# A change to a kernel

A Trainium2 kernel in raw Bass. Each change is traced through the code before it is run; then its result is given, and at the end why.

## The inputs

From the reference program:

~~~python
D_MODEL = 1024
BATCH = 1
SEQ = 128
DEPTH = 2
DEC_BATCH = 1
DEC_SEQ = 512
PAST_LEN = 128
GRID_W = 64
D_SSM = 1024
HEAD_DIM_SSM = 64
N_HEADS_SSM = D_SSM // HEAD_DIM_SSM
N_GROUPS_SSM = 4
D_STATE = 128
D_CONV = 5
SSD_CHUNK = 128
CONV_DIM = D_SSM + 2 * N_GROUPS_SSM * D_STATE
D_GMLP = 1024
N_GROUPS_GMLP = 8
GMLP_GROUP_DIM = D_GMLP // N_GROUPS_GMLP
GMLP_CHUNK = 128
IN_SIZES = (CONV_DIM, D_SSM, 2 * N_HEADS_SSM, D_GMLP, D_GMLP, D_GMLP, D_MODEL, D_MODEL)
D_IN = CONV_DIM + D_SSM + 2 * N_HEADS_SSM + 3 * D_GMLP + 2 * D_MODEL
EPS = 1e-6
kernel_name = 'hybrid_ssd_gmlp_diffusion_step'
_drawn_inputs = setup_inputs
def setup_inputs(seed: int = 0) -> dict:
    key = jax.random.key(seed)
    ks = jax.random.split(key, 24)
    nrm = jax.random.normal
    f32 = jnp.float32
    dt_lo = CONV_DIM + D_SSM
    dt_hi = dt_lo + 2 * N_HEADS_SSM
    w_in = nrm(ks[5], (DEPTH, D_MODEL, D_IN), f32) * D_MODEL ** -0.5
    w_in = w_in.at[:, :, dt_lo:dt_hi].multiply(0.1)
    dt_init = jnp.exp(jax.random.uniform(ks[8], (DEPTH, 2, N_HEADS_SSM), f32,
                                         np.log(1e-3), np.log(1e-1)))
    dt_bias = dt_init + jnp.log(-jnp.expm1(-dt_init))
    return {
        'x_prompt': nrm(ks[0], (BATCH, SEQ, D_MODEL), f32),
        'x_sample': nrm(ks[1], (DEC_BATCH, DEC_SEQ, D_MODEL), f32),
        'state_ssm': 0.5 * nrm(ks[2], (DEC_BATCH, DEPTH, 2, N_HEADS_SSM, HEAD_DIM_SSM, D_STATE), f32),
        'c': nrm(ks[3], (DEC_BATCH, D_MODEL), f32),
        'c_ctx': nrm(ks[4], (D_MODEL,), f32),
        'w_ada': nrm(ks[6], (DEPTH, D_MODEL, 3 * D_MODEL), f32) * 0.5 * D_MODEL ** -0.5,
        'b_ada': 0.01 * nrm(ks[7], (DEPTH, 3 * D_MODEL), f32),
        'norm_w': 1.0 + 0.1 * nrm(ks[9], (DEPTH, D_MODEL), f32),
        'w_in': w_in,
        'conv_w': nrm(ks[10], (DEPTH, D_CONV, CONV_DIM), f32) * D_CONV ** -0.5,
        'conv_b': 0.01 * nrm(ks[11], (DEPTH, CONV_DIM), f32),
        'dt_bias': dt_bias,
        'a_log': jnp.log(jax.random.uniform(ks[12], (DEPTH, 2, N_HEADS_SSM), f32, 1.0, 16.0)),
        'd_skip': 1.0 + 0.1 * nrm(ks[13], (DEPTH, N_HEADS_SSM), f32),
        'ssm_norm_w': 1.0 + 0.1 * nrm(ks[14], (DEPTH, D_SSM), f32),
        'w_out_m': nrm(ks[15], (DEPTH, D_SSM, D_MODEL), f32) * D_SSM ** -0.5,
        'sgu_ln_w': 1.0 + 0.1 * nrm(ks[16], (DEPTH, D_GMLP), f32),
        'sgu_ln_b': 0.1 * nrm(ks[17], (DEPTH, D_GMLP), f32),
        'w_sp': nrm(ks[18], (DEPTH, N_GROUPS_GMLP, GMLP_CHUNK, GMLP_CHUNK), f32) * GMLP_CHUNK ** -0.5,
        'b_sp': 1.0 + 0.1 * nrm(ks[19], (DEPTH, N_GROUPS_GMLP, GMLP_CHUNK), f32),
        'w_out_g': nrm(ks[20], (DEPTH, D_GMLP, D_MODEL), f32) * D_GMLP ** -0.5,
        'w_out': nrm(ks[21], (DEPTH, D_MODEL, D_MODEL), f32) * D_MODEL ** -0.5,
        'final_norm_w': 1.0 + 0.1 * nrm(ks[22], (D_MODEL,), f32),
    }
def setup_inputs(seed=0):
    import zlib
    import numpy as np
    out = dict(_drawn_inputs(seed))
    spreads = {}
    factors = {'conv_b': 2.886,
     'd_skip': 12.576,
     'sgu_ln_w': 5.518,
     'sgu_ln_b': 4.897,
     'b_sp': 5.325,
     'ssm_norm_w': 2.768}
    for name, (base, spread) in spreads.items():
        noise = np.random.default_rng([zlib.crc32(name.encode()), seed]).standard_normal(out[name].shape)
        drawn = base * np.exp(spread * noise) if base else spread * noise
        out[name] = __import__('jax').numpy.asarray(drawn.astype(out[name].dtype))
    for name, factor in factors.items():
        out[name] = (out[name] * factor).astype(out[name].dtype)
    return out
~~~

## The kernel

This version passes the check below. Parts that the changes do not touch are left out, as marked.

~~~python
from contextlib import ExitStack
import concourse.bass as bass
from concourse import mybir
P = 128
DEPTH, DM = 2, 1024
KC = DM // P
CTX, LAT = 128, 512
TOK = CTX + LAT
HALF = TOK // 2
GW, GH = 64, LAT // 64
NCH = TOK // P
NH, HD, NG = 16, 64, 4
HPG = NH // NG
GC = HPG * HD
# ... lines 15 to 19 left out
PITCH = (RAW + 7) // 8 * 8
NCONV = 16
EPS = 1e-6
N_TILES = 1 + NCONV + 8 + 16 + 8 + 32 + 8
T_CONV, T_V, T_UZ, T_ZM, T_S5, T_OUT = 1, 17, 25, 41, 49, 81
F32 = mybir.dt.float32
F32R = mybir.dt.float32r
ALU = mybir.AluOpType
ACT = mybir.ActivationFunctionType
AXX = mybir.AxisListType.X
# ... lines 30 to 41 stand in the diff
    return [x for _, x in sorted(out)]
class Chain:
    def __init__(self, eng, sem):
        self.eng, self.sem, self.n = eng, sem, 0
    def mark(self, ins):
        ins.then_inc(self.sem, 1)
        self.n += 1
        return self.n
    def wait(self, n=None):
        self.eng.wait_ge(self.sem, self.n if n is None else n)
# ... lines 52 to 54 left out
def build(nc, xT, wts, wada, cT, bada, normw, finalw, ssmw, convw, dtb, alog, dskip, lnw, lnb,
# ... lines 56 to 71 left out
    h_hi = new("h_hi", [P, KC, TOK], F32R)
    h_lo = new("h_lo", [P, KC, TOK], F32R)
    w_st = new("w_st", [P, 2, KC * P])
    w_hi = new("w_hi", [P, 2, KC * P], F32R)
    w_lo = new("w_lo", [P, 2, KC * P], F32R)
    r_v = region(ACTB)
    v_tok = place("v_tok", [P, NCH, DM], r_v)
# ... lines 79 to 86 left out
    x_tok = place("x_tok", [P, NCH, DM], r_x)
# ... lines 88 to 96 left out
    xo = place("xo", [P, 2, PITCH], r_t + 20 * PITCH)
# ... lines 98 to 110 left out
    c_buf = [place(f"c_buf{i}", [P, TOK], r_c + i * TOK * 4) for i in range(5)]
# ... lines 112 to 130 left out
    ident = new("ident", [P, P])
# ... lines 132 to 147 left out
    rv = new("rv", [P, NCH, 1])
    rst = new("rst", [P, 2, NCH])
# ... lines 150 to 153 left out
    X = [ctx.enter_context(nc.psum_tensor(f"X{i}", [P, 512], F32)) for i in range(4)]
    def sem(name):
        return ctx.enter_context(nc.semaphore(name))
    w_landed = [sem("w_landed0"), sem("w_landed1")]
    w_split, tile_done, w_go = sem("w_split"), sem("tile_done"), sem("w_go")
    acc_free = [sem("acc_free0"), sem("acc_free1")]
    consts_in, consts_made, x_in = sem("consts_in"), sem("consts_made"), sem("x_in")
    x_stored, out_done, wsp_in = sem("x_stored"), sem("out_done"), sem("wsp_in")
    st_in, st_stored = sem("st_in"), sem("st_stored")
    ada_in = [sem("ada_in0"), sem("ada_in1")]
    ada_used, ada_mm = sem("ada_used"), sem("ada_mm")
    pre_in = [sem(f"pre_in{i}") for i in range(2 * NF)]
    row_mm, row_out, job_read = sem("row_mm"), sem("row_out"), sem("job_read")
    c_in, ct_ready, sc_ready = sem("c_in"), sem("ct_ready"), sem("sc_ready")
    sq_ready, sq_used, ssq_ready, stat_ready = sem("sq_ready"), sem("sq_used"), sem("ssq_ready"), sem("stat_ready")
    root_ready, rstd_ready, rbc_ready = sem("root_ready"), sem("rstd_ready"), sem("rbc_ready")
    hpre_ready, hhi_ready, h_ready = sem("hpre_ready"), sem("hhi_ready"), sem("h_ready")
    dte_arg, dte_ready = sem("dte_arg"), sem("dte_ready")
    dtu_ready, dtl_ready, dta_ready = sem("dtu_ready"), sem("dtl_ready"), sem("dta_ready")
    tmT_ready, tm_ready, cum_mm = sem("tmT_ready"), sem("tm_ready"), sem("cum_mm")
    cum_stored, cum_in = sem("cum_stored"), [sem("cum_in0"), sem("cum_in1")]
# ... lines 175 to 180 stand in the diff
    gm_ready, gb_ready = sem("gm_ready"), sem("gb_ready")
    m_ready, y_out, y_ready = sem("m_ready"), sem("y_out"), sem("y_ready")
    zt_ready = sem("zt_ready")
    pbb_mm, pbb_ready, sp_mm, sp_used = sem("pbb_mm"), sem("pbb_ready"), sem("sp_mm"), sem("sp_used")
    ya_ready, yghi_ready, yg_ready = sem("ya_ready"), sem("yghi_ready"), sem("yg_ready")
    yT_mm, y2_ready, ymhi_ready, ym_ready = sem("yT_mm"), sem("y2_ready"), sem("ymhi_ready"), sem("ym_ready")
    ry_ready, gt_ready, mg_ready, mhi_ready, mh_ready = sem("ry_ready"), sem("gt_ready"), sem("mg_ready"), sem("mhi_ready"), sem("mh_ready")
    fin_ready = sem("fin_ready")
    s_act, s_dve, s_pool = sem("s_act"), sem("s_dve"), sem("s_pool")
    def ada_first(n):
        return ada_pre[:, n, :, :] if n < 4 * NF - 1 else ada_st[:, 0, :, :]
    def acc_of(t):
        return acc[t % 2]
    def f(ap):
        return ap.bitcast(F32)
    def chunk_off(c):
        return 0 if c == 0 else LAT0 + P * (c - 1)
# ... lines 198 to 211 stand in the diff
            L, q, hf = JOBS_LATER[n // 4]
            sp.dma_start(ada_st[:, n % 2, :, :], wada[L, q, hf, n % 4, :, :, :]).then_inc(ada_in[n % 2], 16)
        def load_consts():
            for dst, src in ((bada_sb, bada), (normw_sb, normw), (finalw_sb, finalw), (ssmw_sb, ssmw),
                             (convw_sb, convw), (dtb_sb, dtb), (ea, alog), (dskip_sb, dskip), (lnw_sb, lnw)):
                dst = dst[:]
                sp.dma_start(dst, src).then_inc(consts_in, 16)
        sp.dma_start(c_sb[:, :, :], cT).then_inc(c_in, 16)
        for n in range(4 * NF):
            L, q, hf = JOBS_FIRST[n // 4]
            sp.dma_start(ada_first(n), wada[L, q, hf, n % 4, :, :, :]).then_inc(pre_in[n // 2], 16)
            if n == 3:
# ... lines 224 to 244 stand in the diff
        sp.wait_ge(out_done, 16 * KC)
        sp.wait_ge(st_stored, 32 * NG * DEPTH)
        sp.wait_ge(x_stored, 16)
    @block.gpsimd
    def _(pool):
# ... lines 250 to 252 left out
        nc.gpsimd.memset(ident[:, :], 0.0)
# ... lines 254 to 260 left out
        nc.gpsimd.affine_select(out=ident[:, :], in_=ident[:, :], compare_op=ALU.not_equal, fill=1.0,
                                base=0, pattern=[[-1, P]], channel_multiplier=1).then_inc(consts_made, 1)
        def split(slot, landed, done):
            pool.wait_ge(w_landed[slot], landed)
            if done is not None:
                pool.wait_ge(tile_done, done)
                pool.sem_inc(w_go, 1)
            nc.gpsimd.tensor_copy(w_hi[:, slot, :], w_st[:, slot, :]).then_inc(s_pool, 1)
        def split_lo(slot, n):
            pool.wait_ge(s_pool, n)
            nc.gpsimd.tensor_tensor(w_lo[:, slot, :], w_st[:, slot, :], f(w_hi[:, slot, :]),
                                    ALU.subtract).then_inc(w_split, 1)
        base = own.n
        for slot in range(2):
            split(slot, 16, None)
            split_lo(slot, base + slot + 1)
        with pool.Fori(1, DEPTH * N_TILES // 2) as i:
            for slot in range(2):
                split(slot, 16 * i + 16, 2 * i + slot - 1)
                split_lo(slot, 2 * i + (base + slot + 1))
    @block.tensor
    def _(pe):
        mm = nc.tensor.matmul
# ... lines 284 to 290 stand in the diff
                for n, (w, x) in enumerate(((w_hi, hi), (w_lo, hi), (w_hi, lo))):
                    if ready is not None and n != 1:
                        pe.wait_ge(ready[n // 2], 8 * ready[2] + k + 1)
                    for hf in range(2):
                        last = mm(a[:, hf, 0:HALF], w[:, s, cols], x[:, k, hf * HALF:(hf + 1) * HALF],
                                  start=(k == 0 and n == 0), stop=(k == KC - 1 and n == 2))
                if k == KC - 1:
                    last.then_inc(tile_done, 1)
# ... lines 299 to 304 stand in the diff
                pe.wait_ge(job_read, DVE_FIRST)
            for v in range(2):
                for j in range(4):
                    last = nc.tensor.transpose(X[2 + v][:, P * j:P * (j + 1)], ada_acc[n % 2][:, v, P * j:P * (j + 1)],
                                               ident[:, :])
            last.then_inc(ada_mm, 1)
        def first_mm(n):
# ... lines 312 to 315 left out
            for k in range(KC):
                if k % 4 == 0:
                    pe.wait_ge(pre_in[(at + k // 2) // 2], 32)
                last = mm(acc[n % 2][0:2, 0, :], sc[:, 1, k, :], ada_first(at + k // 2)[:, k % 2, :],
                          start=(k == 0), stop=(k == KC - 1))
            last.then_inc(row_mm, 1)
        def first_tp(n):
# ... lines 323 to 325 left out
            for j in range(4):
                last = nc.tensor.transpose(X[2][:, 0:8].rearrange("p (v j) -> p j v", v=2)[:, j, :],
                                           ada_row[:, n % 2, P * j:P * (j + 1)], ident[0:2, 0:2])
            last.then_inc(ada_mm, 1)
        def stat_mm(n):
            pe.wait_ge(ssq_ready, n + 1)
            for c in range(NCH):
                last = mm(X[0][:, c:c + 1], ssq[:, P * c:P * (c + 1)], ones[:, 0:1], start=True, stop=True)
            last.then_inc(stat_ready, 1)
        def stat_bc(n):
            pe.wait_ge(rstd_ready, n + 1)
            for c in range(NCH):
# ... lines 338 to 348 stand in the diff
            for c in range(NCH):
                last = nc.tensor.transpose(X[2][:, 64 * c:64 * (c + 1)], dta[:, P * c:P * (c + 1)], ident[0:64, 0:64])
            last.then_inc(tmT_ready, 1)
        def dt_cums2(L):
            pe.wait_ge(tm_ready, L + 1)
            mm(X[3][:, 0:80], tri[:, 0, :], tm[:, :, 32:48], start=True, stop=True)
            mm(X[3][:, 80:160], tri[:, 1, :], tm[:, :, 48:64], start=True, stop=True)
            mm(X[3][:, 160:320], ones[:, :], tm[:, :, 32:64], start=True, stop=True).then_inc(cum_mm, 1)
        def dt_cums3(L):
            for d in range(2):
                for c in range(NCH):
                    last = mm(xcols((X[0], X[1]), c)[32 * d:32 * d + NH, :],
                              tm[:, c, 32 + NH * d:32 + NH * (d + 1)], tri[:, d, :], start=True, stop=True)
            last.then_inc(cumT_mm, 1)
        def a_burst(L, a):
            if a > 0:
                c, g = A_UNITS[a - 1]
                n = NU * L + a
                pe.wait_ge(bt_ready, n)
                pe.wait_ge(xw_ready, n)
                if n > 1:
                    pe.wait_ge(s_out, n - 1)
                s = (a - 1) % 2
                cols = slice(0, GC) if c == 1 else slice(GC, 2 * GC) if c == NCH - 1 else slice(0, 2 * GC)
                mm(X[3][:, cols], bt[:, s, :], xw[:, s, :, :, :].rearrange("p d h w -> p (d h w)")[:, cols],
# ... lines 374 to 381 stand in the diff
            base = NU * L
            if b >= 2:
                u = b - 2
                c, g = B_UNITS[u]
                s = u % 2
                pe.wait_ge(m_ready, base + u + 1)
                if u > 0:
# ... lines 389 to 395 stand in the diff
                    last = mm(y, mmat[:, s, h, :], x_tok[:, c, g * GC + h * HD:g * GC + (h + 1) * HD],
                              start=True, stop=True)
                if c > 0:
                    cg = bc[:, 4 + g, off:off + P]
                    cols = slice(g * GC, (g + 1) * GC)
                    for d in range(2):
                        last = mm(X[u % 2][:, d * GC:(d + 1) * GC], cg, states[2 * (c - 1) + d][:, cols],
                                  start=True, stop=True)
                if b >= NU:
                    last.then_inc(fbg_ready, 1)
            if b < NU:
                c, g = B_UNITS[b]
                off = chunk_off(c)
                if b == 0:
                    pe.wait_ge(s_out, NU * (L + 1))
                else:
                    pe.wait_ge(gm_ready, base + b)
                mm(X[2][:, 0:P], bc[:, g, off:off + P], bc[:, 4 + g, off:off + P],
                   start=True, stop=True).then_inc(fbg_ready, 1)
        def pbb_products(L):
            pe.wait_ge(wsp_in, 48 * (L + 1))
            pe.wait_ge(y_ready, NU * (L + 1))
            for g in range(8):
                o = X[2 + g // 4][:, P * (g % 4):P * (g % 4 + 1)]
                mm(o, lnb_sb[:, P * g:P * (g + 1)], wsp_sb[:, g, :], start=True, stop=False)
                last = mm(o, ones[0:1, :], bsp_row[0:1, P * g:P * (g + 1)], start=False, stop=True)
            last.then_inc(pbb_mm, 1)
        def spatial(L, g):
            if g == 0:
                pe.wait_ge(ln_ready, NCH * (L + 1))
                pe.wait_ge(pbb_ready, 2 * (L + 1))
            else:
                pe.wait_ge(sp_used, 8 * L + g)
            for c in range(NCH):
                last = mm(xcols((X[2], X[3]), c), v_tok[:, c, P * g:P * (g + 1)], wsp_sb[:, g, :],
                          start=True, stop=True)
            last.then_inc(sp_mm, 1)
        def y_transposes(L, j):
            if j == 0:
                pe.wait_ge(y_ready, NU * (L + 1))
            else:
                pe.wait_ge(y2_ready, 8 * L + j)
            for c in range(NCH):
                last = nc.tensor.transpose(xcols((X[0], X[1]), c), x_tok[:, c, P * j:P * (j + 1)], ident[:, :])
# ... lines 440 to 450 left out
        for L in range(DEPTH):
            T0 = L * N_TILES
            if L > 0:
                stat_mm(2 * L)
# ... lines 455 to 470 stand in the diff
                    dt_cums2(L)
# ... lines 472 to 491 stand in the diff
                tile(T0 + T_ZM + j, *h, hooks=hooks)
                y_transposes(L, j)
            for j in range(8):
                t = T0 + T_S5 + 4 * j
                job = 1 + j
                tile(t, *h, hooks=[(3, lambda: spatial(L, 7))] if j == 0 else [])
# ... lines 498 to 508 left out
            for j in range(8):
                tile(T0 + T_OUT + j, *h,
# ... lines 511 to 513 left out
        stat_mm(2 * DEPTH)
        stat_bc(2 * DEPTH)
    @block.scalar
    def _(act):
        own = Chain(act, s_act)
        A = nc.scalar.activation
        def free(t, ins):
            ins.then_inc(acc_free[t % 2], 1)
        def pieces(a, dst_ctx, dst_lat, L, parts=P):
            n0 = (HALF - CTX) // GW
# ... lines 524 to 527 left out
            return [(dst_ctx, a[0:parts, 0, 0:CTX]),
                    (lat[:, 0:n0, :], a[0:parts, 0, CTX:HALF].rearrange("p (r w) -> p r w", w=GW)),
                    (lat[:, n0:GH, :], a[0:parts, 1, 0:HALF].rearrange("p (r w) -> p r w", w=GW))]
        def root(n):
            act.wait_ge(stat_ready, n + 1)
            A(rst[:, 0, :], X[0][:, 0:NCH], ACT.Sqrt, scale=1.0 / DM, bias=eps_sb[:, 0:1]).then_inc(root_ready, 1)
        def warm_root():
            own.link(A(warm[:, :], eps_sb[:, :], ACT.Sqrt))
        def square(n, k, src):
            if k >= 2:
                act.wait_ge(sq_used, 7 * n + k - 1)
# ... lines 539 to 548 stand in the diff
            act.wait_ge(row_mm, n + 1)
            if n >= 2:
                act.wait_ge(ada_mm, n - 1)
            A(ada_row[:, n % 2, :], acc[n % 2][0:2, 0, :], ACT.Copy).then_inc(row_out, 1)
        row_copy(0)
# ... lines 554 to 560 left out
        own.link(A(ea[:, :], ea[:, :], ACT.Exp))
        act.wait_ge(job_read, NF)
        for L in range(DEPTH):
            T0 = L * N_TILES
            if L > 0:
                root(2 * L)
            for k in range(KC):
                act.wait_ge(hpre_ready, 8 * L + k + 1)
                for v, cols in ((0, slice(0, CTX)), (1, slice(CTX, TOK))):
                    last = A(h_hi[:, k, cols], c_buf[k % 4][:, cols], ACT.Identity, bias=mods[:, 3 * L, v, k:k + 1])
                last.then_inc(hhi_ready, 1)
            act.wait_ge(tile_done, T0 + 1)
            for dst, src in pieces(acc_of(T0), c_buf[0][0:32, 0:CTX], c_buf[0][0:32, CTX:TOK], L, 32):
                last = A(dst, src, ACT.Identity, bias=dtb_sb[:, L:L + 1])
            free(T0, last)
            def a_copies(a):
                if a > 0:
                    c, g = A_UNITS[a - 1]
                    n = NU * L + a
                    act.wait_ge(s_mm, n)
                    cols = slice(g * GC, (g + 1) * GC)
                    if c == 0:
                        if g > 0 or L > 0:
                            act.wait_ge(st_stored, 32 * (NG * L + g))
                        A(ctx_st[:, :], X[3][:, :], ACT.Copy).then_inc(s_out, 1)
                        act.wait_ge(s_out, n)
                        for d in range(2):
                            act.dma_start(st_out[L, d, :, cols], ctx_st[:, d * GC:(d + 1) * GC])\
                                .then_inc(st_stored, 16)
                    else:
                        if c < NCH - 1:
                            last = A(states[2 * c][:, cols], X[3][:, 0:GC], ACT.Copy)
                        if c > 1:
                            last = A(states[2 * (c - 2) + 1][:, cols], X[3][:, GC:2 * GC], ACT.Copy)
                        last.then_inc(s_out, 1)
                if a < NU:
                    n = NU * L + a
                    act.wait_ge(bt_mm, n + 1)
                    if a >= 2:
# ... lines 600 to 608 stand in the diff
                        act.wait_ge(x_stored, 16)
                    x_copy(i - 11)
                if i < NCONV:
                    t = T0 + T_CONV + i
                    act.wait_ge(tile_done, t + 1)
                    if i >= 2:
                        act.wait_ge(cv_ready, NCONV * L + i - 1)
# ... lines 616 to 618 left out
                    for dst, src in pieces(acc_of(t), r[:, PAD:PAD + CTX], r[:, PAD + LAT0:PAD + LAT0 + LAT], L):
                        last = A(dst, src, ACT.Copy)
                    free(t, last)
                if i == 0:
                    act.wait_ge(dte_arg, L + 1)
                    A(c_buf[1][0:32, :], c_buf[1][0:32, :], ACT.Exp, scale=-1.0).then_inc(dte_ready, 1)
                    act.wait_ge(dtu_ready, L + 1)
                    A(c_buf[3][0:32, :], c_buf[2][0:32, :], ACT.Ln).then_inc(dtl_ready, 1)
                if i == 3:
                    act.wait_ge(tmT_ready, L + 1)
                    A(tm[:, :, :], X[2][:, 0:NCH * 64].rearrange("p (c r) -> p c r", r=64), ACT.Copy)\
                        .then_inc(tm_ready, 1)
                if i == 7:
                    act.wait_ge(cum_ready, L + 1)
                    for d in range(2):
                        act.dma_start(cum_dram[L, NH * d:NH * (d + 1), :], cum_t[32 * d:32 * d + NH, :])\
# ... lines 635 to 643 stand in the diff
                    if n > 0:
                        act.wait_ge(conv_done, n)
                    A(cvt[:, 0:CW], cv[:, (i - 1) % 2, 0:CW], ACT.Tanh).then_inc(cvt_ready, 1)
# ... lines 647 to 664 stand in the diff
                    h = NH * d + HPG * g
# ... lines 666 to 672 stand in the diff
                        act.wait_ge(d_ready, NU * L + n)
                        d = dmat[:, (n - 1) % 2, :, :]
                        A(d, d, ACT.Exp).then_inc(e_ready, 1)
                        if n + 1 < NU:
                            load_cum(n + 1)
                    if n < NU:
                        c, g = B_UNITS[n]
                        act.wait_ge(cum_in[n % 2], 32 * (NU // 2 * L + n // 2 + 1))
                        if n >= 2:
                            act.wait_ge(m_ready, NU * L + n - 1)
                        for h in range(HPG):
                            j = HPG * g + h
                            last = A(dmat[:, n % 2, h, :], cum_bc[n % 2][:, 0, h, :], ACT.Identity,
                                     bias=ncf[:, c, j:j + 1])
                        last.then_inc(t_ready, 1)
                        act.wait_ge(gm_ready, NU * L + n + 1)
                        for h in range(HPG):
                            j = NH + HPG * g + h
                            last = A(gdt[:, n % 2, h, :], gm[:, n % 2, 1, :], ACT.Copy, scale=tm[:, c, j:j + 1])
                        last.then_inc(gb_ready, 1)
                    if n == NCH + 2:
                        act.wait_ge(vvar, L + 1)
                        A(rv[:, :, :], mv[:, :, 1:2], ACT.Sqrt, bias=eps_sb[:, 0:1]).then_inc(vroot, 1)
                    continue
                t = T0 + T_UZ + n
                act.wait_ge(tile_done, t + 1)
# ... lines 699 to 705 left out
                else:
                    if n > 1:
                        evacuated(act, t - 2)
                    A(halves(c_buf[0]), acc_of(t)[:, :, 0:HALF], ACT.Tanh, scale=0.5).then_inc(zt_ready, 1)
            act.wait_ge(y_ready, NU * (L + 1))
# ... lines 711 to 713 left out
            for j in range(8):
# ... lines 715 to 720 left out
                act.wait_ge(tile_done, t + 1)
# ... lines 722 to 725 left out
                A(halves(c_buf[0]), acc_of(t)[:, :, 0:HALF], ACT.Tanh, scale=0.5).then_inc(zt_ready, 1)
                act.wait_ge(y2_ready, 8 * L + j + 1)
                square(2 * L + 1, j, c_buf[1][:, :])
                A(ym_hi[:, j, :], c_buf[1][:, :], ACT.Copy, scale=ssmw_sb[:, L, j:j + 1]).then_inc(ymhi_ready, 1)
                act.wait_ge(ya_ready, 8 * L + j + 1)
                A(yg_hi[:, j, :], c_buf[4][:, :], ACT.Copy).then_inc(yghi_ready, 1)
            act.dma_start(xr[:, :, :], xT if L == 0 else x_mid).then_inc(x_in, 16)
            for j in range(8):
                t = T0 + T_S5 + 4 * j
                for b, tt in ((0, t), (1, t + 2)):
                    act.wait_ge(tile_done, tt + 1)
# ... lines 737 to 739 left out
                    if j == 0 and b == 0:
# ... lines 741 to 743 left out
                        A(c_buf[2][:, 0:CTX], X[1][:, 0:P], ACT.Copy, scale=0.5).then_inc(ry_ready, 1)
            for k in range(KC):
                act.wait_ge(mg_ready, 8 * L + k + 1)
                A(h_hi[:, k, :], mg[:, k, :], ACT.Copy).then_inc(mhi_ready, 1)
# ... lines 748 to 755 left out
    def _(dve):
        own = Chain(dve, s_dve)
        TT, STT, TS = nc.vector.tensor_tensor, nc.vector.scalar_tensor_tensor, nc.vector.tensor_scalar
        def free(t, ins):
            ins.then_inc(acc_free[t % 2], 1)
        def per_head(ap, w):
            return ap.unsqueeze(2).broadcast_to([P, ap.shape[1], w])
        def ada(n):
            job, part = n // 4, n % 4
            if job == 0:
                src = ada_first(4 * DVE_FIRST + n)
                dve.wait_ge(pre_in[(4 * DVE_FIRST + n) // 2], 32)
            else:
                src = ada_st[:, n % 2, :, :]
                dve.wait_ge(ada_in[n % 2], 16 * ((n - 4) // 2 + 1))
            if part == 0 and job >= 2:
                dve.wait_ge(ada_mm, DVE_FIRST + 1 if job == 2 else NF + job - 2)
            if part > 0:
                dve.wait_ge(ada_used, n)
            for kk in range(2):
                k = 2 * part + kk
                for v in range(2):
                    o, w, s = ada_acc[job % 2][:, v, :], src[:, kk, :], sc[:, 1, k, v:v + 1]
                    ins = TS(o, w, s, None, ALU.mult) if k == 0 else \
                        STT(out=o, in0=w, scalar=s, in1=o, op0=ALU.mult, op1=ALU.add)
                    if kk == 1 and v == 1:
                        ins.then_inc(ada_used, 1)
                    else:
                        own.mark(ins)
                if kk == 0:
                    own.wait()
        def job_out(n):
            L, q, hf = (JOBS_FIRST + JOBS_LATER)[n]
            dve.wait_ge(ada_mm, n + 1)
            cols = slice(4 * hf, 4 * hf + 4)
# ... lines 791 to 797 left out
            TT(mods[:, 3 * L + q, :, cols], total,
               bada_sb[:, 3 * L + q, cols].unsqueeze(1).broadcast_to([P, 2, 4]), ALU.add).then_inc(job_read, 1)
# ... lines 800 to 804 left out
        def add_square(n, k):
            dve.wait_ge(sq_ready, 8 * n + k + 1)
            src = c_buf[2 + k % 2][:, :]
# ... lines 808 to 831 left out
        for L in range(DEPTH):
            T0 = L * N_TILES
# ... lines 834 to 838 left out
            for k in range(KC + lag):
# ... lines 840 to 849 left out
                if k >= lag:
                    kk = k - lag
                    dve.wait_ge(hhi_ready, 8 * L + kk + 1)
# ... lines 853 to 861 left out
            def dt_abs():
                evacuated(dve, T0)
                x = c_buf[0][0:32, :]
                STT(out=c_buf[1][0:32, :], in0=x, scalar=-1.0, in1=x, op0=ALU.mult, op1=ALU.max).then_inc(dte_arg, 1)
                dve.wait_ge(dte_ready, L + 1)
                TS(c_buf[2][0:32, :], c_buf[1][0:32, :], 1.0, None, ALU.add).then_inc(dtu_ready, 1)
# ... lines 868 to 890 left out
            def cum_rows():
                dve.wait_ge(cumT_mm, L + 1)
                for d, sign in ((0, 1.0), (1, -1.0)):
                    rows = slice(32 * d, 32 * d + NH)
                    TS(cum_t[rows, P:TOK], X[0][rows, :], sign, None, ALU.mult)
                    last = TS(cum_t[rows, 0:P], X[1][rows, 0:P], sign, None, ALU.mult)
                last.then_inc(cum_ready, 1)
            def state_weights():
                dve.wait_ge(ex_ready, L + 1)
                for d in range(2):
                    last = TT(ex[:, d, :, :], ex[:, d, :, :], tm[:, :, NH * d:NH * (d + 1)], ALU.mult)
                own.link(last)
# ... lines 903 to 909 stand in the diff
                for d in range(2):
                    last = TT(xw[:, a % 2, d, :, :], xg, per_head(ex[:, d, c, HPG * g:HPG * (g + 1)], HD), ALU.mult)
                last.then_inc(xw_ready, 1)
            dt_abs()
            for i in range(NCONV + 1):
                if i == NCONV - 1:
                    a_unit(0)
                    a_unit(1)
                if i < NCONV:
                    evacuated(dve, T0 + T_CONV + i)
                    ch = (i + 8) % NCONV
                    w = convw_sb[:, L, ch, :]
                    r, o = raw[:, i % 2, :], cv[:, i % 2, 0:CW]
                    if NCONV * L + i > 1:
                        dve.wait_ge(conv_done, NCONV * L + i - 1)
# ... lines 925 to 932 left out
                if i > 0:
                    n = i - 1
                    dve.wait_ge(cvt_ready, NCONV * L + i)
                    if n < 8:
                        dst = bc[:, n, :]
# ... lines 938 to 944 stand in the diff
                    dt_finish()
                if i == 5:
                    decay_args()
                if i == 6:
# ... lines 949 to 951 left out
            for a in range(2, NU):
                a_unit(a)
            dve.wait_ge(st_in, 32 * (L + 1))
            dve.wait_ge(s_out, NU * (L + 1))
            for i in range(NCH - 2):
                for d in range(2):
                    c = 1 + i if d == 0 else NCH - 1 - i
# ... lines 959 to 964 left out
                    if i == NCH - 3 and d == 1:
# ... lines 966 to 968 left out
            def layer_norm(b):
                if 1 <= b <= NCH:
# ... lines 971 to 986 left out
            def b_unit(b):
                if 1 <= b <= NU:
                    s = (b - 1) % 2
                    c, g = B_UNITS[b - 1]
                    dve.wait_ge(gb_ready, NU * L + b)
# ... lines 992 to 996 left out
                    dve.wait_ge(e_ready, NU * L + b)
                    if b >= 3:
                        dve.wait_ge(fbg_ready, (NU + 2) * L + b)
                    TT(mmat[:, s, :, :], dmat[:, s, :, :], gdt[:, s, :, :], ALU.mult).then_inc(m_ready, 1)
                dve.wait_ge(fbg_ready, (NU + 2) * L + b + 1)
                if b < NU:
                    s = b % 2
                    if b >= 2:
                        dve.wait_ge(m_ready, NU * L + b - 1)
                    TT(gm[:, s, 0, :], X[2][:, 0:P], tri[:, 0, :], ALU.mult)
                    TT(gm[:, s, 1, :], X[2][:, 0:P], maskb[:, :], ALU.mult).then_inc(gm_ready, 1)
                if b >= 2:
# ... lines 1009 to 1011 left out
                    hs = slice(HPG * g, HPG * (g + 1))
                    yb = yab[:, 1, :, :]
                    flat = [yab[:, i, :, :].rearrange("p h w -> p (h w)") for i in range(2)]
                    if b > 2:
                        dve.wait_ge(y_ready, NU * L + b - 2)
# ... lines 1017 to 1025 left out
                if b < NU:
                    c, g = B_UNITS[b]
                    s = b % 2
                    dve.wait_ge(t_ready, NU * L + b + 1)
# ... lines 1030 to 1032 left out
                                   in1=dmat[:, s, h, :], op0=ALU.add, op1=ALU.min)
                    last.then_inc(d_ready, 1)
                if b >= 2:
                    dve.wait_ge(y_out, NU * L + b - 1)
                    TT(xf, flat[0], flat[1], ALU.add).then_inc(y_ready, 1)
# ... lines 1038 to 1052 stand in the diff
                    evacuated(dve, t - 1)
                    own.mark(TT(uz[:, j, :], uz[:, j, :], c_buf[1][:, :], ALU.mult))
            own.wait()
            for j in range(8):
                t = T0 + T_ZM + j
# ... lines 1058 to 1062 left out
                free(t, STT(out=halves(c_buf[1]), in0=halves(c_buf[0]), scalar=1.0,
                            in1=acc_of(t)[:, :, 0:HALF], op0=ALU.add, op1=ALU.mult))
                evacuated(dve, t)
                dve.wait_ge(yT_mm, n + 1)
                cx = c_buf[1][:, 0:CTX]
                STT(out=cx, in0=X[1][:, 0:P], scalar=0.5, in1=cx, op0=ALU.mult, op1=ALU.mult)
                lat = c_buf[1][:, CTX:TOK].rearrange("p (r w) -> p r w", w=GW)
                src = X[0][:, :].rearrange("p (r w) -> p r w", w=GW) if L % 2 == 0 else \
                    X[0][:, :].rearrange("p (w r) -> p r w", r=GH)
                STT(out=lat, in0=src, scalar=0.5, in1=lat, op0=ALU.mult, op1=ALU.mult).then_inc(y2_ready, 1)
# ... lines 1073 to 1076 left out
                STT(out=c_buf[4][:, CTX:TOK].rearrange("p (c n) -> p c n", n=P),
                    in0=X[2][:, :].rearrange("p (c n) -> p c n", n=P), scalar=lnw_sb[:, L, j:j + 1],
                    in1=pbb[:, j, :].unsqueeze(1).broadcast_to([P, NCH - 1, P]), op0=ALU.mult, op1=ALU.add)
                STT(out=c_buf[4][:, 0:CTX], in0=X[3][:, 0:P], scalar=lnw_sb[:, L, j:j + 1], in1=pbb[:, j, :],
                    op0=ALU.mult, op1=ALU.add).then_inc(sp_used, 1)
                add_square(2 * L + 1, j)
                dve.wait_ge(sp_used, n + 1)
# ... lines 1084 to 1089 left out
                TT(yg_lo[:, j, :], c_buf[4][:, :], f(yg_hi[:, j, :]), ALU.subtract).then_inc(yg_ready, 1)
            def merge_lo(k):
                dve.wait_ge(mhi_ready, 8 * L + k + 1)
                TT(h_lo[:, k, :], mg[:, k, :], f(h_hi[:, k, :]), ALU.subtract).then_inc(mh_ready, 1)
            for j in range(8):
# ... lines 1095 to 1099 left out
                for b, tt in ((0, t + 1), (1, t + 3)):
# ... lines 1101 to 1104 left out
                    if b == 0:
                        dve.wait_ge(tile_done, tt + 1)
# ... lines 1107 to 1110 left out
                    else:
# ... lines 1112 to 1114 left out
                        dve.wait_ge(tile_done, tt + 1)
# ... lines 1116 to 1128 left out
            for j in range(8):
                t = T0 + T_OUT + j
                dve.wait_ge(tile_done, t + 1)
# ... lines 1132 to 1144 left out
        dve.wait_ge(rbc_ready, 2 * DEPTH + 1)
# ... lines 1146 to 1151 left out
def kernel(**inputs):
# ... lines 1153 to 1158 left out
        L, _, n = w.shape
        return w.reshape(L, KC, P, n // P, P).transpose(0, 3, 2, 1, 4).reshape(L, n // P, P, KC * P)
    def cols(v):
# ... lines 1162 to 1172 left out
    wts = np.concatenate([tiles(dt), xbc_t[:, 8:], xbc_t[:, :8], v_t, uz, zm_t, s5, out_t], axis=1)
    wts = wts.reshape(DEPTH * N_TILES, P, KC * P)
# ... lines 1175 to 1202 left out
~~~

## The check

Each version is built for the chip and then run in the instruction-level simulator with its race detector on. The run must end, and the outputs must be finite and agree with the reference within bounds. A version can fail by a data race, a semaphore race, a deadlock, NaN or inf, wrong values, a read of memory that it has not written, or a refusal by the build. The simulator fills memory that was never written with NaN and refuses most reads of bytes that still belong to an earlier tile.

## Change 1, to the kernel above

~~~diff
--- before.py
+++ after.py
@@ -30,12 +30,19 @@
 A_UNITS = [(c, g) for g in range(NG) for c in range(NCH)]
 B_UNITS = [(c, g) for c in range(NCH) for g in range(NG)]
 NU = len(A_UNITS)
-A_STEPS = (2, 5, 8)
+V_ORDER = [(0, 2, "x", 5), (1, 0, "a", 0), (1, 3, "a", 1), (1, 4, "x", 6), (2, 0, "a", 2), (2, 1, "x", 7),
+           (2, 2, "a", 3), (2, 4, "a", 4)] + \
+          [(3 + n // 3, 2 * (n % 3), "a", 5 + n) for n in range(12)] + \
+          [(7, c, "a", 17 + n) for n, c in enumerate((0, 1, 3, 4))]
 B_STEPS = [9 + 28 * b // 5 for b in range(NU + 2)]
 JOBS_FIRST = [(0, q, h) for q in (1, 0) for h in (0, 1)]
 NF = len(JOBS_FIRST)
 DVE_FIRST = 2
 JOBS_LATER = [(0, 2, 0), (0, 2, 1)] + [(1, q, h) for q in range(3) for h in (0, 1)]
+def turn(t):
+    return t - 8 * (t // N_TILES + (t % N_TILES >= T_V + 8))
+def at_v(unit, chunk):
+    return [(what, n) for u, c, what, n in V_ORDER if (u, c) == (unit, chunk)]
 def order_uz():
     out = [((8 * (n + 1), 1), ("tile", n)) for n in range(16)]
     out += [((at, 0), ("burst", b)) for b, at in enumerate(B_STEPS)]
@@ -175,6 +182,7 @@
     cumT_mm, cum_ready, ex_arg, ex_ready = sem("cumT_mm"), sem("cum_ready"), sem("ex_arg"), sem("ex_ready")
     pads_ready, cv_ready, cvt_ready, conv_done = sem("pads_ready"), sem("cv_ready"), sem("cvt_ready"), sem("conv_done")
     tp_ready, tp_out, ln_ready = sem("tp_ready"), sem("tp_out"), sem("ln_ready")
+    v_mm, v_out = sem("v_mm"), sem("v_out")
     bt_mm, bt_ready, xw_ready, s_mm, s_out = sem("bt_mm"), sem("bt_ready"), sem("xw_ready"), sem("s_mm"), sem("s_out")
     scan_done, vvar, vroot = sem("scan_done"), sem("vvar"), sem("vroot")
     fbg_ready, t_ready, d_ready, e_ready = sem("fbg_ready"), sem("t_ready"), sem("d_ready"), sem("e_ready")
@@ -198,14 +206,24 @@
     def xcols(pair, c):
         return pair[1][:, 0:P] if c == 0 else pair[0][:, P * (c - 1):P * c]
     def evacuated(eng, t):
-        eng.wait_ge(acc_free[t % 2], t // 2 + 1)
+        eng.wait_ge(acc_free[t % 2], turn(t) // 2 + 1)
+    def v_bank(L, c):
+        if c == 2:
+            return X[1][:, :]
+        return acc_of(L * N_TILES + T_V - 2 + c // 3)[:, c % 3, :]
     def halves(buf):
         return buf[:, 0:TOK].rearrange("p (b n) -> p b n", b=2)
     block = ctx.enter_context(nc.Block())
     @block.sync
     def _(sp):
-        def weight(t, slot):
-            sp.dma_start(w_st[:, slot, :], wts[t, :, :]).then_inc(w_landed[slot], 16)
+        def weight(t):
+            slot, n = t % 2, t % N_TILES - T_V
+            if 0 <= n < 8:
+                t0, cols = t - n % 4 - (n - n % 4) + 4 * (n // 4), slice(256 * (n % 4), 256 * (n % 4 + 1))
+                sp.dma_start(w_st[:, slot, :].rearrange("p (j c) -> p j c", j=4),
+                             wts[t0:t0 + 4, :, cols].rearrange("j p c -> p j c")).then_inc(w_landed[slot], 16)
+            else:
+                sp.dma_start(w_st[:, slot, :], wts[t, :, :]).then_inc(w_landed[slot], 16)
         def ada(n):
             if n >= 2:
                 sp.wait_ge(ada_used, 4 + n - 1)
@@ -224,21 +242,15 @@
                 sp.dma_start(xr[:, :, :], xT).then_inc(x_in, 16)
                 load_consts()
             if n in (7, 11):
-                weight(n // 11, n // 11)
-        def stream(lo, hi):
-            with sp.Fori(lo // 2, hi // 2) as i:
-                for slot in range(2):
-                    sp.wait_ge(w_split, 2 * i + slot - 1)
-                    weight(2 * i + slot, slot)
-        stream(2, 50)
-        for n in range(4 * len(JOBS_LATER)):
-            t = 50 + n
+                weight(n // 11)
+        for t in range(2, DEPTH * N_TILES):
             sp.wait_ge(w_split, t - 1)
-            weight(t, t % 2)
-            if n == 0:
-                sp.wait_ge(sp_used, 8)
-            ada(n)
-        stream(82, DEPTH * N_TILES)
+            weight(t)
+            n = t - T_S5 - 1
+            if 0 <= n < 4 * len(JOBS_LATER):
+                if n == 0:
+                    sp.wait_ge(sp_used, 8)
+                ada(n)
         for k in range(KC):
             sp.wait_ge(fin_ready, k + 1)
             sp.dma_start(yT[:, k, :], xr[:, k, :]).then_inc(out_done, 16)
@@ -284,7 +296,7 @@
         def tile(t, hi, lo, ready=None, hooks=()):
             pe.wait_ge(w_split, t + 1)
             if t >= 2:
-                pe.wait_ge(acc_free[t % 2], t // 2)
+                pe.wait_ge(acc_free[t % 2], turn(t) // 2)
             a, s = acc_of(t), t % 2
             for k in range(KC):
                 cols = slice(k * P, (k + 1) * P)
@@ -299,6 +311,27 @@
                 for at, hook in hooks:
                     if at == k + 1:
                         hook()
+        def v_unit(L, i, hook):
+            T0, t = L * N_TILES, L * N_TILES + T_V + i
+            pe.wait_ge(w_split, t + 1)
+            w3 = [w[:, t % 2, :].rearrange("p (j k f) -> p k j f", j=4, k=2) for w in (w_hi, w_lo)]
+            for c in range(NCH):
+                if i == 0 and c in (0, 3):
+                    evacuated(pe, T0 + T_V - 2 + c // 3)
+                if i == 4:
+                    pe.wait_ge(v_out, 2 * NCH * L + c + 1)
+                o = v_bank(L, c).rearrange("p (j f) -> p j f", j=4)
+                tok = slice(P * c, P * (c + 1))
+                for kk in range(2):
+                    k = 2 * (i % 4) + kk
+                    for n, (x, w) in enumerate(((h_hi, 0), (h_hi, 1), (h_lo, 0))):
+                        last = mm(o, x[:, k, tok], w3[w][:, kk, :, :],
+                                  start=(k == 0 and n == 0), stop=(k == KC - 1 and n == 2))
+                if c == NCH - 1:
+                    last.then_inc(tile_done, 1)
+                elif i % 4 == 3:
+                    last.then_inc(v_mm, 1)
+                hook(c)
         def job_mm(n):
             pe.wait_ge(ada_used, 4 * (n + 1))
             if n == 0:
@@ -338,11 +371,21 @@
                 last = mm(xcols((X[0], X[1]), c), rst[:, 1, c:c + 1].broadcast_to([P, P]), ident[:, :],
                           start=True, stop=True)
             last.then_inc(rbc_ready, 1)
-        def transposes(src, n):
+        def x_transposes(L, j):
+            n = 8 * L + j
+            pe.wait_ge(conv_done, NCONV * L + 9 + j)
+            if j == 0:
+                pe.wait_ge(cum_ready, L + 1)
             if n > 0:
                 pe.wait_ge(tp_out, n)
+            if j == 6:
+                pe.wait_ge(bt_ready, NU * L + 2)
+            if j == 7:
+                pe.wait_ge(bt_ready, NU * L + 3)
             for c in range(NCH):
-                last = nc.tensor.transpose(xcols((X[0], X[1]), c), src(c), ident[:, :])
+                o = X[2][:, P:2 * P] if c == 0 else X[0][:, P * (c - 1):P * c]
+                off = chunk_off(c)
+                last = nc.tensor.transpose(o, xo[:, j % 2, off:off + P], ident[:, :])
             last.then_inc(tp_ready, 1)
         def dt_cums(L):
             pe.wait_ge(dta_ready, L + 1)
@@ -374,8 +417,8 @@
                    start=True, stop=True).then_inc(s_mm, 1)
             if a < NU:
                 c, g = A_UNITS[a]
-                if c == 0:
-                    pe.wait_ge(tp_out, 16 * L + 2 * (g + 1))
+                if a <= 4:
+                    pe.wait_ge(tp_out, 8 * L + (6, 6, 7, 8, 8)[a])
                 off = chunk_off(c)
                 nc.tensor.transpose(X[2][:, 0:P], bc[:, g, off:off + P], ident[:, :]).then_inc(bt_mm, 1)
         def b_burst(L, b):
@@ -389,7 +432,7 @@
                     pe.wait_ge(y_out, base + u)
                 if u == HPG:
                     pe.wait_ge(scan_done, L + 1)
-                    pe.wait_ge(tp_out, 16 * (L + 1))
+                    pe.wait_ge(v_out, 2 * NCH * (L + 1))
                 off = chunk_off(c)
                 for h in range(HPG):
                     y = X[3][:, h * HD:(h + 1) * HD]
@@ -455,16 +498,8 @@
                 stat_bc(2 * L)
             h = (h_hi, h_lo)
             tile(T0, *h, ready=(hhi_ready, h_ready, L))
-            def x_transposes(j):
-                pe.wait_ge(conv_done, NCONV * L + 9 + j)
-                if j == 0:
-                    pe.wait_ge(cum_ready, L + 1)
-                transposes(lambda c: xo[:, j % 2, chunk_off(c):chunk_off(c) + P], 16 * L + j)
-            def v_transposes(j):
-                evacuated(pe, T0 + T_V + j)
-                transposes(lambda c: c_buf[j % 2][:, P * c:P * (c + 1)], 16 * L + 8 + j)
             for i in range(NCONV):
-                tile(T0 + T_CONV + i, *h, hooks=[(2, lambda: x_transposes(i - 11))] if i >= 11 else [])
+                tile(T0 + T_CONV + i, *h, hooks=[(2, lambda: x_transposes(L, i - 11))] if i >= 11 else [])
                 if i == 2:
                     dt_cums(L)
                 if i == 4:
@@ -472,20 +507,20 @@
                 if i == 5:
                     dt_cums3(L)
             for i in range(8):
-                def bursts(n):
-                    return lambda: a_burst(L, n)
-                hooks = [(s, bursts(3 * i + n)) for n, s in enumerate(A_STEPS) if 3 * i + n <= NU]
-                if i < 2:
-                    hooks.append((1, lambda: x_transposes(5 + 2 * i)))
-                hooks.append((6, (lambda: v_transposes(i - 1)) if i >= 1 else (lambda: x_transposes(6))))
-                tile(T0 + T_V + i, *h, hooks=hooks)
+                def v_hook(c):
+                    for what, n in at_v(i, c):
+                        if what == "x":
+                            x_transposes(L, n)
+                        else:
+                            a_burst(L, n)
+                v_unit(L, i, v_hook)
             for n in range(16):
                 hooks = []
                 for b, at in enumerate(B_STEPS):
                     if 8 * n < at <= 8 * (n + 1):
                         hooks.append((at - 8 * n, (lambda b=b: b_burst(L, b))))
-                if n == 0:
-                    hooks.append((6, lambda: v_transposes(7)))
+                if n < 2:
+                    pe.wait_ge(v_out, 2 * NCH * L + (7, 10)[n])
                 tile(T0 + T_UZ + n, *h, hooks=hooks)
             for j in range(8):
                 hooks = [(8, lambda: pbb_products(L))] if j == 0 else [(4, lambda: spatial(L, j - 1))]
@@ -539,10 +574,6 @@
             elif n > 0:
                 act.wait_ge(ssq_ready, n)
             A(c_buf[2 + k % 2][:, :], src, ACT.Square).then_inc(sq_ready, 1)
-        def tp_copy(dst, n):
-            act.wait_ge(tp_ready, n + 1)
-            A(dst[:, 1:NCH, :], X[0][:, :].rearrange("p (c n) -> p c n", n=P), ACT.Copy)
-            A(dst[:, 0, :], X[1][:, 0:P], ACT.Copy).then_inc(tp_out, 1)
         act.wait_ge(c_in, 16)
         A(sc[:, 0, :, :], c_sb[:, :, :], ACT.Tanh, scale=0.5).then_inc(ct_ready, 1)
         def row_copy(n):
@@ -600,9 +631,10 @@
                         act.wait_ge(s_mm, n - 1)
                     A(bt[:, a % 2, :], X[2][:, 0:P], ACT.Copy).then_inc(bt_ready, 1)
             def x_copy(j):
-                tp_copy(x_tok[:, :, P * j:P * (j + 1)], 16 * L + j)
-            def v_copy(j):
-                tp_copy(v_tok[:, :, P * j:P * (j + 1)], 16 * L + 8 + j)
+                dst = x_tok[:, :, P * j:P * (j + 1)]
+                act.wait_ge(tp_ready, 8 * L + j + 1)
+                A(dst[:, 1:NCH, :], X[0][:, :].rearrange("p (c n) -> p c n", n=P), ACT.Copy)
+                A(dst[:, 0, :], X[2][:, P:2 * P], ACT.Copy).then_inc(tp_out, 1)
             for i in range(NCONV + 1):
                 if 11 <= i < NCONV:
                     if L > 0 and i == 11:
@@ -635,9 +667,6 @@
                             .then_inc(cum_stored, 16)
                     act.wait_ge(ex_arg, L + 1)
                     A(ex[:, :, :, :], ex[:, :, :, :], ACT.Exp).then_inc(ex_ready, 1)
-                if i == NCONV:
-                    x_copy(5)
-                    a_copies(0)
                 if i >= 1:
                     n = NCONV * L + i - 1
                     act.wait_ge(cv_ready, n + 1)
@@ -647,18 +676,19 @@
             act.dma_start(states[0][:, :], h0[L, 0, :, :]).then_inc(st_in, 16)
             act.dma_start(states[2 * (NCH - 2) + 1][:, :], h0[L, 1, :, :]).then_inc(st_in, 16)
             for i in range(8):
-                t = T0 + T_V + i
-                if i == 1:
-                    x_copy(7)
-                for n in range(3):
-                    if n == 2:
-                        v_copy(i - 1) if i >= 1 else x_copy(6)
-                    if 0 < 3 * i + n <= NU:
-                        a_copies(3 * i + n)
-                act.wait_ge(tile_done, t + 1)
-                if i >= 2:
-                    act.wait_ge(tp_ready, 16 * L + 8 + i - 1)
-                free(t, A(halves(c_buf[i % 2]), acc_of(t)[:, :, 0:HALF], ACT.Gelu_apprx_tanh))
+                for c in range(NCH):
+                    if i % 4 == 3:
+                        if c == NCH - 1:
+                            act.wait_ge(tile_done, T0 + T_V + i + 1)
+                        else:
+                            act.wait_ge(v_mm, 8 * L + 4 * (i // 4) + c + 1)
+                        A(v_tok[:, c, 512 * (i // 4):512 * (i // 4 + 1)], v_bank(L, c), ACT.Gelu_apprx_tanh)\
+                            .then_inc(v_out, 1)
+                    for what, n in at_v(i, c):
+                        if what == "x":
+                            x_copy(n)
+                        else:
+                            a_copies(n)
             def load_cum(b):
                 c, g = B_UNITS[b]
                 for d in range(2):
@@ -666,7 +696,6 @@
                     act.dma_start(cum_bc[b % 2][:, d, :, :],
                                   cum_dram[L, h:h + HPG, P * c:P * (c + 1)].partition_broadcast(P))\
                         .then_inc(cum_in[b % 2], 16)
-            v_copy(7)
             for what, n in order_uz():
                 if what == "burst":
                     if 1 <= n <= NU:
@@ -903,7 +932,7 @@
             def a_unit(a):
                 c, g = A_UNITS[a]
                 n = NU * L + a
-                dve.wait_ge(tp_out, 16 * L + 2 * (g + 1))
+                dve.wait_ge(tp_out, 8 * L + 2 * (g + 1))
                 if a >= 2:
                     dve.wait_ge(s_mm, n - 1)
                 xg = x_tok[:, c, g * GC:(g + 1) * GC].rearrange("p (h w) -> p h w", w=HD)
@@ -938,7 +967,7 @@
                     else:
                         dst = xo[:, n % 2, 0:CW]
                         if n >= 10:
-                            dve.wait_ge(tp_ready, 16 * L + n - 9)
+                            dve.wait_ge(tp_ready, 8 * L + n - 9)
                     STT(out=dst, in0=cvt[:, 0:CW], scalar=1.0, in1=cv[:, n % 2, 0:CW],
                         op0=ALU.add, op1=ALU.mult).then_inc(conv_done, 1)
                 if i == 0:
@@ -1038,15 +1067,13 @@
             for what, n in order_uz():
                 if what == "burst":
                     if n == 0:
-                        dve.wait_ge(tp_out, 16 * (L + 1))
+                        dve.wait_ge(v_out, 2 * NCH * (L + 1))
                     b_unit(n)
                     layer_norm(n)
                     continue
                 t, j = T0 + T_UZ + n, n // 2
                 if n % 2 == 1:
                     dve.wait_ge(zt_ready, 16 * L + j + 1)
-                    if n == 1:
-                        dve.wait_ge(tp_ready, 16 * (L + 1))
                     free(t, STT(out=halves(c_buf[1]), in0=halves(c_buf[0]), scalar=1.0,
                                 in1=acc_of(t)[:, :, 0:HALF], op0=ALU.add, op1=ALU.mult))
                     evacuated(dve, t)
~~~

### Trace

1. The hunks in order.
 - Constants: `A_STEPS` goes; `V_ORDER`, `turn`, `at_v` arrive.
 - Semaphores `v_mm`, `v_out` are added.
 - `evacuated` uses `turn(t)`. `v_bank` maps chunks 0,1,3,4 to acc banks and chunk 2 to `X[1]`.
 - SP: `weight(t)` has a gathered DMA for V tiles; the `Fori` streams become one Python loop.
 - PE: `tile` waits `turn(t)//2`; `v_unit` is new; `x_transposes` sends chunk 0 to `X[2][:, P:2P]` instead of `X[1]`; `a_burst`, `b_burst` and the UZ loop have new waits.
 - ACT: `tp_copy` and `v_copy` go, `x_copy` is inlined, and Gelu goes from PSUM straight into `v_tok`.
 - DVE: `tp_out` and `tp_ready` counts go from 16 to 8 per layer; the burst-0 wait becomes `v_out`; one `tp_ready` wait is dropped.

2. `turn`. N_TILES = 1+16+8+16+8+32+8 = 89. V tiles no longer call `free`, so 81 frees occur per layer. t=16: turn 16, target 9 on `acc_free[0]`; tiles 0,2..16 give 9. t=25: turn 17, target 9 on `acc_free[1]`; 1..15 give 8 and 25 the ninth. t=89: turn 81, target 41 on slot 1, being the 82nd free and odd. t=104 (T0+15 in layer 1): turn 96, target 49 on slot 0, which matches 0,2..96. Eight is even, so parity holds. In `tile`, t=25 waits 8 (tile 15 freed) and t=26 waits 9 (tile 16 freed). The counts are exact.

3. Weight gather. For n = 0..7, `t0 = t - n%4 - (n - n%4) + 4 * (n // 4)` reduces to t − n%4, the first tile of the group of four. Columns 256·(n%4) are k-chunks 2(n%4) and the next, because `tiles` lays a row out as (KC, P). The slot then holds (j, k, f) = 4·2·128 = 1024 elements, the split used by `"p (j k f) -> p k j f"`. Both DMA sides are [128,4,256], with partitions leading on the SBUF side. Each call still gives one +16. Old waits `2 * i + slot - 1` equal t−1, as now; `ada` index t−50 is unchanged. GpSimd's `tile_done` requirement still gets one increment per V tile, on chunk 4's last matmul, after every read of that slot.

4. The product. `mm(o, x[:, k, tok], w3[w][:, kk, :, :])` takes h (128 by 128 tokens) as lhsT and 512 weight columns as rhs, so the output is tokens by features, one full 2 KiB bank. Both operands are F32R. The three products are hi·hi, hi·lo and lo·hi, as in `tile`. `start` falls at k=0, n=0 in units 0 and 4, `stop` at k=7 in units 3 and 7. Can another start clear bits inside this four-unit group? The Trainium skill's PSUM page says a starting matmul clears its whole bank. In between, PE writes only `X[0]`, `X[2]`, `X[3]`, none of them V banks. Hence no.

5. Ownership of V banks before the first write. Chunks 0,1 are both banks of `acc_of(T0+15)`, chunks 3,4 those of `acc_of(T0+16)`; PE calls `evacuated` for each at c=0 and c=3. Chunk 2 is `X[1]`: its last use is `dt_cums3`, read by `cum_rows`, and PE waited `cum_ready` at x_transposes 0. `x_transposes` no longer writes `X[1]`.

6. Reuse of V banks. Unit 4 chunk c waits `v_out` 10L+c+1, which is the Gelu read of that bank. UZ tile 0 uses the slot of tile 15 (25 odd; 114 and 104 both even) and waits 10L+7, second-half chunks 0 and 1 read. Tile 1 waits 10L+10, chunks 3 and 4 read. `X[1]` next appears in `b_burst` at u≥4, after `v_out` 10(L+1). That line replaced a `tp_out` wait protecting `X[0]`; is `X[0]` still safe? `a_burst(3)` on PE already waited `tp_out` 8L+8. It is.

7. `v_mm` counts. Four per half, from chunks 0..3; ACT waits 8L+4(i//4)+c+1. Chunk 4 uses `tile_done` T0+17+i+1. `v_tok[:, c, 512 * (i // 4)...]` covers 1024 columns over two halves.

8. Does ACT's read of `X[2][:, P:2P]` collide with PE's write of `X[2][:, 0:P]` in the same bank, or the reverse? The order is x5, a0, a1, x6, a2, x7, a3, a4.
 - x0..x5 against `tm`: `dt_cums2` waited `tm_ready`, so the old reader is finished.
 - a0 and a1 wait `tp_out` 6: x5 copied.
 - x6 waits `bt_ready` 2: a1's copy done.
 - a2 waits 7; x7 waits `bt_ready` 3; a3 and a4 wait 8.
 Successive a-bursts are separated by `pe.wait_ge(bt_ready, n)`. Every alternation is closed in both layers, since the counts carry 8L and NU·L.

9. Deadlock check. x5 (unit 0, chunk 2) needs `conv_done` 14 and `tp_out` 5; ACT copied x4 at i=15. DVE at i=15 runs `a_unit(0)`, needing `tp_out` 2, available since x1. DVE's n=15 waits `tp_ready` 6, which is x5, and x5 does not need n=15. x7 needs `conv_done` 16, which needs only x5 and `cvt_ready` 16, issued by ACT before its V loop. a1 needs `xw_ready` 1, made at DVE i=15. x6 needs `bt_ready` 2, from `a_copies(1)`, which needs `bt_mm` 2 that PE issued at a1. a2 needs `tp_out` 7, from ACT's next entry.

10. Middle and last trips. At unit 3 chunk 0, PE finishes the matmuls, gives `v_mm`, then runs a5 waiting `s_out` 4; ACT did a4 earlier, then Gelu, then `a_copies(5)`. At unit 4 chunk 0, PE waits `v_out` 1, given before ACT's a5. Unit 7: a17..a20 at chunks 0,1,3,4; a20 waits `s_out` 19, from ACT's a19 at chunk 3, with chunk 4's Gelu not in front of it. UZ tile 0 then waits `v_out` 7 with nothing circular. `V_ORDER` has a0..a20 once each and x5..x7 once each; x0..x4 stay in the conv loop.

11. `tp_ready` and `xo`: n=10 waits 8L+1, x0 done, before rewriting slot 0; n=15 waits 8L+6, x5 done, slot 1. In `a_unit`, g=3 waits 8L+8, the last x copy. Correct.

12. Removed DVE wait at UZ n=1. It protected `c_buf[1]` from PE's V transposes; PE no longer reads `c_buf` there, and ACT's Gelu no longer writes it. ACT's rewrite of `c_buf[0]` is still held by `evacuated(act, t - 2)` from n=3 on; at n=1 its former readers belong to the dt stage, behind later `cv_ready` waits.

13. First reads of `v_tok`: DVE burst 0 waits `v_out` 10(L+1), and PE `spatial` waits `ln_ready`. The order of the x and a steps relative to each other is the old one, and `v_tok` is still written only after x7. Some region placements are left out, but no write has moved ahead of one it formerly followed on the printed lines.

14. Legality: a strided 3-D moving operand of 512 columns fits one bank; ACT reads fp32 PSUM and writes SBUF; `acc` rows are 512 wide, as `first_mm` uses them. Two more semaphores are small against the 256 on the core, of which some are reserved.

15. Weighing: no fault follows from the printed lines. The riskiest new access is x chunk 0 sharing bank `X[2]` with the B transposes, closed by `pe.wait_ge(bt_ready, NU * L + 2)` and its +3 twin together with the `(6, 6, 7, 8, 8)[a]` waits. The remaining doubt lies in unprinted lines. The forecast is a pass.

Verdict before the run: it passes the check (chance of passing: 88 in 100).

### Result

The version passed the check. It also gave the right result on a Trainium2 chip.

## Why change 1 passed

A near version failed with a data race:

~~~text
PsumBankConflict: PSUM bank conflict (core 0): PE WRITE(acc0) and the earlier Activation READ(acc0) both use PSUM bank 1, partitions 0-31, and nothing orders them: the earlier instruction is Activation instruction #186 and engine PE is only synchronized with Activation instructions through #185.
Prior Instruction I-10929 : ACT Activation wait:S[tile_done]>=25 out=[dt.float32@v_tok_54_set+4608:[[5120, 128], [1, 512]]] in=[dt.float32@acc0_set+512:[[1024, 128], [1, 512]], 0, 1, 0] func=ActivationFunctionType.Gelu_apprx_tanh  update:S[v_out]++1
[cut]
~~~

From that version to this one:

~~~diff
--- before.py
+++ after.py
@@ -515,5 +515,4 @@
                             a_burst(L, n)
                 v_unit(L, i, v_hook)
-            pe.wait_ge(v_out, 2 * NCH * L + 9)
             for n in range(16):
                 hooks = []
@@ -521,4 +520,6 @@
                     if 8 * n < at <= 8 * (n + 1):
                         hooks.append((at - 8 * n, (lambda b=b: b_burst(L, b))))
+                if n < 2:
+                    pe.wait_ge(v_out, 2 * NCH * L + (7, 10)[n])
                 tile(T0 + T_UZ + n, *h, hooks=hooks)
             for j in range(8):
~~~

The easiest break is the hand-over of the V banks to the UZ tiles. V units free nothing on `acc_free`, so for t=26 `tile` waits only `turn(26) // 2` = 9, already met when conv tile 16 was evacuated. In unit 7 the Gelu reads of chunks 0 to 3 are also ordered by the `s_out` and `bt_ready` waits of a20, which ACT meets after chunk 3's Gelu; the read of chunk 4 is ordered before tile 26's first writes only by `pe.wait_ge(v_out, 2 * NCH * L + (7, 10)[n])`. By `v_bank`, chunk 4 sits in bank 1 of `acc_of(T0 + 16)`, which in layer 0 is acc0, and UZ tile 1 (t=26) writes acc0. Its Gelu is the tenth `v_out`.

The near version waited once, before the loop, for `2 * NCH * L + 9`: chunk 3 of the second half, not chunk 4. The message names that tenth read: `tile_done` at least 25 (t=24), `v_tok` at 4608 = 4·1024+512, acc0 at element 512, bank 1. The writer is likely tile 26's first second-half matmul, since its burst hook comes only after k=0. The new pair waits 7 before tile 0 (chunks 0 and 1, acc1) and 10 before tile 1 (chunks 3 and 4).

The deciding rule, two engines on one bank and quadrant unordered, comes from the message; the PSUM page agrees. On a chip the near version was not run.

The trace in hindsight. The forecast was right. Step 6 decided it: "Tile 1 waits 10L+10, chunks 3 and 4 read" is exactly the order that the near version lacked by one.

Step 13 is false where it says "no write has moved ahead of one it formerly followed": the old `v_copy(1)`, columns 128 to 255, ran after `a_copies(7)`; now the first Gelu in unit 3 writes columns 0 to 511 of chunk 0 before `a_copies(5)`. It was harmless, as the pass shows.

Steps 12 and 13 lean partly on left-out lines. The run settles the doubt about hidden region placements for these inputs. The X[2] sharing that step 15 ranks as riskiest is closed by its quoted waits, but the near failure lay at the UZ hand-over.

To carry over. When a PSUM accumulator gets a second use outside its usual free-count, check the next ordinary tile on each bank: where nothing else orders the last read of that very bank, its wait must reach at least the count at that read, recounted per chunk, since one short then leaves that bank open.
